# A change to a kernel

A Trainium2 kernel in raw Bass. Each change is traced through the code before it is run; then its result is given, and at the end why.

## The inputs

From the reference program:

~~~python
D_MODEL = 1024
BATCH = 1
SEQ = 1024
DEPTH = 2
DEC_BATCH = 8
DEC_SEQ = 4
PAST_LEN = 2048
PAGE_SIZE = 128
N_EVEN = (DEPTH + 1) // 2
N_ODD = DEPTH // 2
H_A = 8
Q_LORA = 384
KV_LORA = 256
QK_NOPE = 64
QK_ROPE = 32
V_HEAD = 64
W_A = H_A * V_HEAD
ROPE_THETA = 10000.0
MLA_SCALE = (QK_NOPE + QK_ROPE) ** -0.5
ATTN_BLOCK = 128
W_B = 512
NB_B = 8
BD_B = W_B // NB_B
CONV_W = 4
LRU_C = 8.0
H_C = 4
DH_C = 128
W_C = H_C * DH_C
MLSTM_CHUNK = 128
G_D = 4
W_D = 512
CHUNK_D = 128
N_MEM = 256
H_M = 4
DH_M = 64
W_M = H_M * DH_M
NORM_EPS = 1e-6
DEEPNORM_ALPHA = (2 * DEPTH) ** 0.25
DEEPNORM_BETA = (8 * DEPTH) ** -0.25
EVEN_SPLITS = (Q_LORA, KV_LORA, QK_ROPE, W_A, W_B, W_B, W_M, W_M)
IN_EVEN = Q_LORA + KV_LORA + QK_ROPE + W_A + 2 * W_B + 2 * W_M
OUT_EVEN = W_A + W_B + W_M
ODD_SPLITS = (W_C, W_C, W_C, H_C, H_C, W_C, W_C, W_D, W_D, W_D, W_M, W_M)
IN_ODD = 5 * W_C + 2 * H_C + 3 * W_D + 2 * W_M
OUT_ODD = W_C + W_D + W_M
~~~

The reference program's inputs, by name, type and shape:

~~~text
x_prompt: float32 [1, 1024, 1024]
x_sample: float32 [8, 4, 1024]
cache_mla_latent: float32 [1, 160, 128, 256]
cache_mla_krope: float32 [1, 160, 128, 32]
state_lru_h: float32 [1, 8, 512]
state_lru_conv: float32 [1, 8, 3, 512]
state_mlstm_c: float32 [1, 8, 4, 128, 128]
state_mlstm_n: float32 [1, 8, 4, 128]
state_mlstm_m: float32 [1, 8, 4]
cache_mem_k: float32 [2, 8, 256, 4, 64]
cache_mem_v: float32 [2, 8, 256, 4, 64]
page_table: int32 [8, 16]
mem_prompt: float32 [1, 256, 1024]
w_in_even: float32 [1, 1024, 2720]
mla_q_norm: float32 [1, 384]
mla_kv_norm: float32 [1, 256]
w_uq: float32 [1, 384, 768]
w_uk: float32 [1, 256, 8, 64]
w_uv: float32 [1, 256, 8, 64]
lru_conv_w: float32 [1, 4, 512]
lru_conv_b: float32 [1, 512]
lru_wa: float32 [1, 8, 64, 64]
lru_ba: float32 [1, 512]
lru_wx: float32 [1, 8, 64, 64]
lru_bx: float32 [1, 512]
lru_lambda: float32 [1, 512]
w_out_even: float32 [1, 1280, 1024]
w_in_odd: float32 [1, 1024, 4616]
mlstm_b_if: float32 [1, 8]
sg_ln_g: float32 [1, 512]
sg_ln_b: float32 [1, 512]
sg_w: float32 [1, 4, 128, 128]
sg_b: float32 [1, 4, 128]
w_out_odd: float32 [1, 1280, 1024]
w_mem_k: float32 [2, 1024, 256]
w_mem_v: float32 [2, 1024, 256]
ln_g: float32 [2, 1024]
ln_b: float32 [2, 1024]
~~~

## The kernel

This version passes the check below. Parts that the changes do not touch are left out, as marked.

~~~python
from contextlib import ExitStack
from collections import namedtuple
import numpy as np
import concourse.bass as bass
from concourse import mybir
ALU = mybir.AluOpType
ACT = mybir.ActivationFunctionType
F32 = mybir.dt.float32
F32R = mybir.dt.float32r
I32 = mybir.dt.int32
AX_X = mybir.AxisListType.X
P = 128
D = 1024
T = 1024
NB, TS = 8, 4
SM = NB * TS
TOK = T + SM
CH = 352
NCH = TOK // CH
KX = D // P
KM = 10
NT = T // P
H, NOPE, ROPE, LAT = 8, 64, 32, 256
QD = NOPE + ROPE
# ... lines 25 to 27 left out
NMEM, HM, DM = 256, 4, 64
# ... lines 29 to 44 left out
G_OUT0 = Group(0, 22, 8, "res", 0, "w_out0", 0, KM)
# ... lines 46 to 56 left out
G_OUT1 = Group(1, 67, 8, "res", 0, "w_out1", 0, KM)
# ... lines 58 to 67 left out
STEPS = [(t, c) for c in range(NCH) for t in range(KX)]
SLOTS_IN1 = [(30, 0), (30, 1), (31, 0), (31, 1), (30, 2), (31, 2)] + slots_of(range(32, 67))
Z_KEYS = SLOTS_IN0 + [(0, t, c) for t, c in STEPS] + SLOTS_IN1 + [(1, t, c) for t, c in STEPS]
ZI = {key: 7 + n for n, key in enumerate(Z_KEYS)}
W_OUT, W_IN1 = (22, 83), 46
USES = ([Use(TILES[t].w, TILES[t].wt, KX) for t in range(22)] + [Use("w_out0", t, KM) for t, c in STEPS]
        + [Use(TILES[t].w, TILES[t].wt, KX) for t in range(30, 67)] + [Use("w_out1", t, KM) for t, c in STEPS])
def use_of(t):
    return t if t < 22 else W_IN1 + t - 30
def done_with(u):
    if u < 22:
        return ZI[(u, 2)]
    if u < W_IN1:
        return ZI[(0, *STEPS[u - W_OUT[0]])]
    if u < W_OUT[1]:
        return ZI[(30 + u - W_IN1, 2)]
    return ZI[(1, *STEPS[u - W_OUT[1]])]
class Steps:
    def __init__(self, eng, sem):
        self.eng, self.sem, self.n = eng, sem, 0
    def mark(self, ins):
        self.n += 1
        ins.then_inc(self.sem, 1)
    def settle(self):
        self.eng.wait_ge(self.sem, self.n)
    def then(self, ins):
        self.mark(ins)
        self.settle()
V_QN, V_KVN, V_CW, V_CB, V_BA, V_BX, V_LAM = 0, 3, 5, 21, 25, 29, 33
V_LNG, V_LNB, V_BI, V_BF, V_M0, NVEC = 37, 53, 69, 70, 71, 72
def build(nc, x, o):
    with ExitStack() as ctx:
# ... lines 100 to 102 left out
        at = {}
        def place(name, shape, offset, dt=F32):
            size = int(np.prod(shape[1:])) * 4
            assert offset % 32 == 0 and offset + size <= END, (name, offset, size)
            at[name] = offset + (size + 31) // 32 * 32
            return nc.alloc_sbuf_tensor_at(name, shape, dt, offset=offset)
        cursor = [BASE]
        def keep(name, shape, dt=F32):
            t = place(name, shape, cursor[0], dt)
            cursor[0] = at[name]
# ... lines 113 to 117 left out
        eps = keep("eps", [P, 1])
# ... lines 119 to 124 left out
        vm = keep("vm", [P, 2, NMEM])
        kmT = keep("kmT", [P, 2, NMEM])
        table = keep("table", [1, NB * NPG], I32)
        W0 = cursor[0]
        wslot = KM * P * 4
        w_raw = place("w_raw", [P, 2, KM * P], W0)
        w_hi = place("w_hi", [P, 2, KM * P], W0 + 2 * wslot, F32R)
        w_lo = place("w_lo", [P, 2, KM * P], W0 + 4 * wslot, F32R)
        S0 = W0 + 2 * wslot
# ... lines 134 to 140 left out
        mx = place("mx", [P, KM, TOK], M0)
        mx_lo = place("mx_lo", [P, KM, TOK], M0, F32R)
        Z0 = M0 + KM * ROWS
        z = place("z", [P, 13, TOK], Z0)
        z1 = place("z1", [P, 14, TOK], Z0)
        mx_hi = place("mx_hi", [P, KM, TOK], Z0, F32R)
# ... lines 147 to 149 left out
        ln_sq = place("ln_sq", [P, KX, CH], at["x_res"])
        ln_sum = place("ln_sum", [P, 2, CH], at["ln_sq"])
        assert at["ln_sum"] <= Z0 + 14 * ROWS
        cursor[0] = S0
        rq = place("rq", [P, TOK], S0)
        cursor[0] = S0 + 2 * ROWS
# ... lines 156 to 161 left out
        qs = keep("qs", [P, 2, NB, H, TS])
        qsr = keep("qsr", [P, NB, H, TS])
        km0 = place("km0", [P, 2, KM * P], S0)[:, :, D:D + NMEM]
        w_mem0 = place("w_mem0", [P, KX, 512], Z0 + 9 * ROWS)
        w_mem1 = place("w_mem1", [P, KX, 512], at["memT1"])
        km1 = place("km1", [P, 2, NMEM], at["w_mem1"])[:, :, :]
# ... lines 168 to 176 left out
        wr = place("wr", [P, 2, 3 * P], at["wh"])
        assert at["wr"] <= S0 and cursor[0] <= X0 + 2 * KX * ROWS
        cursor[0] = X0
        page01 = keep("page", [P, 2, 4, 4, LAT])
# ... lines 181 to 184 left out
        sp_acc = keep("sp_acc", [P, LAT])
# ... lines 186 to 188 left out
        assert cursor[0] <= X0 + 2 * KX * ROWS
        page2 = place("page2", [P, 4, 4, LAT], Z0 + 10 * ROWS)
        pages = [page2[:, :], page01[:, 0], page01[:, 1]]
        ropeT0 = place("ropeT0", [P, 512], at["page2"])
# ... lines 193 to 200 stand in the diff
        xs = place("xs", [P, 4, NB, 7], at["vm"] - 2048)
        c0s = place("c0s", [P, 4, NB, 3], at["xs"])
        assert at["c0s"] <= at["kmT"]
        cursor[0] = Z0 + 15 * ROWS
# ... lines 205 to 213 left out
        cursor[0] = S0 + 2 * ROWS
# ... lines 215 to 218 left out
        assert cursor[0] <= at["rope_b"]
# ... lines 220 to 227 left out
        assert cursor[0] <= M0 + 8 * ROWS and at["km1"] <= M0 + 7 * ROWS
# ... lines 229 to 234 left out
        assert cursor[0] <= Z0 + 14 * ROWS
# ... lines 236 to 239 left out
        assert cursor[0] <= Z0 + 12 * ROWS
        bn = place("bn", [P, 6], Z0 + 15 * ROWS)
        bn2 = place("bn2", [P, 2], at["bn"])
# ... lines 243 to 245 left out
        def in_hole(n, *shapes):
            cursor[0] = hole(n)
            out = [keep(name, shape) for name, shape in shapes]
            assert cursor[0] <= W0 + (n + 1) * wslot
# ... lines 250 to 258 left out
        ns = place("ns", [P, HC, NB], at["cs"])
        assert at["ns"] <= Z0 + 12 * ROWS
# ... lines 261 to 272 left out
        assert cursor[0] <= M0 + 8 * ROWS
# ... lines 274 to 287 left out
        assert cursor[0] <= M0 + 8 * ROWS
        s_vx = place("s_vx", [SM, 2, NB, P], Z0 + 4 * ROWS + 8192)
        ps = ctx.enter_context(nc.psum_tensor("ps", [P, 8, 512], F32))
# ... lines 291 to 302 left out
        v_step, a_step, g_step, p_step = sem("v_step"), sem("a_step"), sem("g_step"), sem("p_step")
# ... lines 304 to 321 left out
        gout_done = sem("gout_done")
# ... lines 323 to 336 left out
        o_ready = sem("o_ready")
        o_done = sem("o_done")
# ... lines 339 to 343 left out
        l96_in = sem("l96_in")
        ltm_z, ltm_ev = sem("ltm_z"), sem("ltm_ev")
        ss_z = sem("ss_z")
# ... lines 347 to 350 left out
        ss_o = sem("ss_o")
        ss_acc = sem("ss_acc")
        ol_ready, olT_z, olT_ev, ya_z, ya_done = (sem(n) for n in ("ol_ready", "olT_z", "olT_ev", "ya_z", "ya_done"))
# ... lines 354 to 361 left out
        mxs_ready = sem("mxs_ready")
# ... lines 363 to 392 left out
        def bank(b, rows=P, n=512, r0=0):
# ... lines 394 to 400 left out
        def act_hi(act, u):
            n = USES[u].k * P
            act.wait_ge(w_in[u % 2], 16 * (u // 2 + 1))
            if u >= 2:
                act.wait_ge(z_ready, done_with(u - 2))
            act.activation(w_hi[:, u % 2, 0:n], w_raw[:, u % 2, 0:n], ACT.Copy).then_inc(w_hi_ready, 1)
        def dve_lo(dve, u):
            n = USES[u].k * P
            dve.wait_ge(w_hi_ready, u + 1)
            dve.tensor_tensor(w_lo[:, u % 2, 0:n], w_raw[:, u % 2, 0:n], w_hi[:, u % 2, 0:n],
                              ALU.subtract).then_inc(w_split, 1)
# ... lines 412 to 422 left out
        def dve_slot(dve, v, t, c):
# ... lines 424 to 429 left out
            out = (z, z1)[tile.layer] if tile.kind == "copy" else mx
            out = out[:, tile.dst, chunk(c)] if not tile.one else mx[0:8, 7, chunk(c)]
            if tile.kind == "copy":
                ins = dve.tensor_copy(out, zz[0:8] if tile.one else zz)
            elif tile.kind == "silu":
                ins = dve.tensor_tensor(out, sig[:, c, :], zz, ALU.mult)
            elif tile.kind == "mulsilu":
                v.then(dve.tensor_tensor(out, out, sig[:, c, :], ALU.mult))
                ins = dve.tensor_tensor(out, out, zz, ALU.mult)
            elif tile.kind == "mul":
                dve.wait_ge(sg_done, min(NT + 1, 3 * (t - 30) + c - CHUNK1 - 17))
                ins = dve.tensor_tensor(out, out, zz, ALU.mult)
            else:
                ins = dve.tensor_tensor(out, out, sig[:, c, :], ALU.mult)
            ins.then_inc(z_free, 1)
# ... lines 445 to 463 left out
        BANK_FREE = {(30, 0): ZI[(0, *STEPS[18])], (30, 1): ZI[(0, *STEPS[19])], (30, 2): ZI[(0, *STEPS[20])],
                     (31, 0): ZI[(0, *STEPS[21])], (31, 1): ZI[(0, *STEPS[22])], (31, 2): ZI[(0, *STEPS[23])]}
# ... lines 466 to 471 left out
        def sp_steps(sp, l):
            sp_use(sp, W_OUT[l])
            for n in range(len(STEPS)):
                if n + 1 < len(STEPS):
                    sp_use(sp, W_OUT[l] + n + 1)
                sp_residual(sp, l, n)
# ... lines 478 to 484 stand in the diff
            if n >= 2:
                sp.wait_ge(z_free, ZI[(l, *STEPS[n - 2])])
            src = (x["xT"], x1d)[l][:, t, chunk(c)]
            sp.dma_start(x_res[:, n % 2, :], src).then_inc(xr_in[n % 2], 16)
        def pe_step(pe, l, n):
            t, c = STEPS[n]
            u = W_OUT[l] + n
            pe.wait_ge(w_split, u + 3)
            if l == 1 and n < NCH:
                pe.wait_ge(z_free, ZI[(66, n)])
            else:
                pe.wait_ge(z_free, ZI[(l, t, c)] - 6)
            if l == 1 and n == NCH:
                pe.wait_ge(vd_ev, NT + 1)
                pe.wait_ge(sg_done, NT + 1)
            if l == 1 and t == 0:
                pe.wait_ge(mxs_ready, HI_BEFORE[1] + KM + c)
            out = bank(n % 6, n=CH)
            for k in range(KM):
                kk = slice(k * P, k * P + P)
                pe.matmul(out, w_hi[:, u % 2, kk], mx_hi[:, k, chunk(c)], start=(k == 0), stop=False)
                pe.matmul(out, w_hi[:, u % 2, kk], mx_lo[:, k, chunk(c)], start=False, stop=False)
                mm = pe.matmul(out, w_lo[:, u % 2, kk], mx_hi[:, k, chunk(c)], start=False, stop=(k == KM - 1))
            mm.then_inc(z_ready, 1)
        def dve_step(dve, v, l, n):
            t, c = STEPS[n]
            dve.wait_ge(z_ready, ZI[(l, t, c)])
            dve.wait_ge(xr_in[n % 2], 16 * (12 * l + n // 2 + 1))
            dve.scalar_tensor_tensor(res[:, t, chunk(c)], x_res[:, n % 2, :], ALPHA, bank(n % 6, n=CH),
                                     ALU.mult, ALU.add).then_inc(z_free, 1)
            if t:
                dve.wait_ge(z_free, ZI[(l, t, c)])
                total = ln_sum[:, c % 2, :]
                first = res[:, 0, chunk(c)] if t == 1 else total
                if t >= 2:
                    dve.wait_ge(ln_a, (KX - 1) * (NCH * l + c) + t - 1)
                dve.tensor_tensor(total, first, res[:, t, chunk(c)], ALU.add).then_inc(ln_a, 1)
# ... lines 522 to 532 left out
        HI_BEFORE = (0, KM + 1)
        def mx_part(buf, l, n):
# ... lines 535 to 537 left out
            return buf[:, MX_ORDER1[n], :] if n < KM - 1 else buf[:, MX_ORDER1[KM - 1], chunk(n - KM + 1)]
        def act_mx_hi(act, l, n):
            if l == 0:
                if n == 0:
                    act.wait_ge(o_done, len(PARTS))
                    act.wait_ge(ms_done, 8)
                elif n == 6:
                    act.wait_ge(z_out, 32)
            elif n == 0:
                act.wait_ge(lstm_done, 1)
                act.wait_ge(vd_z, NT + 1)
            elif n == 4:
                act.wait_ge(st_out, 64)
                act.wait_ge(z_free, ZI[(58, 2)])
            elif n == 6:
                act.wait_ge(sg_done, NT + 1)
                act.wait_ge(z_free, ZI[(65, 2)])
            elif n >= KM - 1:
                act.wait_ge(z_free, ZI[(66, n - KM + 1)])
            act.activation(mx_part(mx_hi, l, n), mx_part(mx, l, n), ACT.Copy).then_inc(hi_ready, 1)
        def dve_mx_lo(dve, l, n):
            dve.wait_ge(hi_ready, HI_BEFORE[l] + n + 1)
            dve.tensor_tensor(mx_part(mx_lo, l, n), mx_part(mx, l, n), mx_part(mx_hi, l, n),
                              ALU.subtract).then_inc(mxs_ready, 1)
        def act_out_projection(act, l):
            if l == 0:
# ... lines 564 to 570 stand in the diff
                    act_hi(act, W_IN1)
                for c, piece in norm_at(NORM_ACT, n):
                    pieces(c, piece)
            if l == 0:
                act_hi(act, W_IN1 + 1)
            for c, piece in LEFT_ACT:
                pieces(c, piece)
        def dve_out_projection(dve, v, l):
            if l == 0:
                dve.wait_ge(hi_ready, KM + 1)
# ... lines 581 to 587 stand in the diff
                    dve_lo(dve, W_IN1)
                for c, piece in norm_at(NORM_DVE, n):
                    pieces(c, piece)
                dve_step(dve, v, l, n)
            if l == 0:
                dve_lo(dve, W_IN1 + 1)
# ... lines 594 to 602 stand in the diff
            pe_norm(pe, l, NCH - 1, "sum")
            if l == 0:
                pe_tiles(pe, [(30, 0)])
            pe_norm(pe, l, NCH - 1, "square")
            if l == 0:
# ... lines 608 to 613 left out
        LAST, A_TILES = NCH - 1, 5
# ... lines 615 to 640 left out
        def dve_norm_pieces(dve, v, l):
            def piece(c, what):
# ... lines 643 to 662 left out
                elif what == "root":
                    dve.wait_ge(ln_r, n + 1)
                    v.then(dve.reciprocal(root, root))
                elif what == "scale1" and c == LAST:
# ... lines 667 to 671 left out
                    v.settle()
# ... lines 673 to 684 left out
        def act_norm_pieces(act, l):
            out = x_next if l == 0 else res
            def piece(c, what):
# ... lines 688 to 694 left out
                elif what == "root":
                    act.wait_ge(ln_v, n + 1)
                    act.activation(ln_sq[:, 0, :], bank(7, n=CH), ACT.Sqrt, scale=1.0 / D,
                                   bias=eps[:, 0:1]).then_inc(ln_r, 1)
                elif what.startswith("affine"):
                    act.wait_ge(ln_n, 2 * n + h + 1)
                    for m in range(4 * h, A_TILES if h and c == LAST else 4 * h + 4):
# ... lines 702 to 704 left out
                elif l == 0:
                    if h and c == LAST:
# ... lines 707 to 712 left out
        def order_of_units():
            for p in range(H // 2):
# ... lines 715 to 722 left out
        UNITS, PARTS, PART_OF, HEAD_UNIT, pos, owner = [], [], [], [], 0, [-1] * 4
        for n, (h, q) in enumerate(order_of_units()):
# ... lines 725 to 730 left out
            if h is None or h % 2 == 0:
                PARTS.append(Part(None if h is None else h // 2, q, nk // P, n, n if h is None else n + 1))
            PART_OF.append(len(PARTS) - 1)
# ... lines 734 to 737 left out
        assert all(n in ISSUE[-1] + ISSUE[n - 1] + ISSUE.get(n - 2, []) for n in range(1, len(UNITS)))
        LAST_HEAD_PART = max(g for g, w in enumerate(PARTS) if w.p is not None)
# ... lines 740 to 745 left out
        def part_done_at(n):
            return PART_OF[n - 1] if n and PARTS[PART_OF[n - 1]].second == n - 1 else None
# ... lines 748 to 757 left out
        M_NEG, M_SUM, M_REC, M_TOP = range(4)
# ... lines 759 to 761 left out
        def piece_of(i):
# ... lines 763 to 765 left out
            p = max(p for p in range(H // 2) if PAIR_PIECE[p] <= i)
# ... lines 767 to 770 left out
        def pe_attention(pe, between):
            def scores(n):
# ... lines 773 to 775 left out
                if u.h is None:
                    for h in range(HM):
                        r = (h % 2) * 64
                        mm = pe.matmul(head_scores(u, h), z[r:r + 64, Z_QM + h // 2, u.q * P:u.q * P + P],
                                       kmT[r:r + 64, h // 2, :], start=True, stop=True)
# ... lines 781 to 801 left out
            def output(g):
                w = PARTS[g]
                pe.wait_ge(pt_ev, FILLS[w.second][1])
                if g:
                    pe.wait_ge(o_done, g)
                if w.p is None:
                    for t in range(2):
                        for kt in range(2):
                            for r in range(2):
                                h = 2 * t + r
                                pe.matmul(ps[64 * r:64 * r + 64, 6, t * P:t * P + P], vm[:, kt, h * 64:h * 64 + 64],
# ... lines 813 to 821 left out
                    mm.then_inc(o_ready, 1)
# ... lines 823 to 834 left out
                mm.then_inc(o_ready, 1)
# ... lines 836 to 844 left out
            output(len(PARTS) - 1)
        def act_attention(act, between):
            def exps(n):
                u = UNITS[n]
                act.wait_ge(mx_ready, n + 1)
                if u.h is None:
                    b = u.q % 2
                    for h in range(HM):
                        ins = act.activation(probs[:, n % 2, NMEM * h:NMEM * h + NMEM], head_scores(u, h), ACT.Exp,
                                             bias=mst[:, b, M_NEG, h:h + 1], scale=MEM_SCALE,
                                             accum_out=mst[:, b, M_SUM, h:h + 1])
                    ins.then_inc(p_ready, 1)
# ... lines 857 to 859 left out
            def evacuate(n):
                u = UNITS[n]
                for f in range(*FILLS[n]):
                    act.wait_ge(pt_z, f + 1)
                    if n >= 4:
                        act.wait_ge(o_ready, PART_OF[n - 4] + 1)
# ... lines 866 to 876 left out
        def dve_attention(dve, v, between):
            def maxima(n):
                u = UNITS[n]
                dve.wait_ge(sc_ready, n + 1)
                if u.h is None:
                    top = mst[:, u.q % 2, M_TOP, :]
                    for r in range(2):
                        v.mark(dve.tensor_reduce(top.rearrange("p (t r) -> p t r", r=2)[:, :, r],
                                                 bank(u.bank + r).rearrange("p (t n) -> p t n", t=2), AX_X, ALU.max))
                    v.settle()
                    dve.tensor_scalar(mst[:, u.q % 2, M_NEG, :], top, -MEM_SCALE, None, ALU.mult).then_inc(mx_ready, 1)
                    return
                s = scores_of(u)
                diag = s[:, u.q * P:u.nk]
                v.then(dve.tensor_tensor(diag, diag, masks[:, 0, :], ALU.add))
                v.then(dve.tensor_reduce(stat[:, 12 + n % 4:13 + n % 4], s, AX_X, ALU.max))
                dve.tensor_scalar(stat[:, n % 4:n % 4 + 1], stat[:, 12 + n % 4:13 + n % 4],
                                  -MLA_SCALE, None, ALU.mult).then_inc(mx_ready, 1)
            def invert(n):
                dve.wait_ge(p_ready, n + 1)
                if UNITS[n].h is None:
                    b = UNITS[n].q % 2
                    dve.reciprocal(mst[:, b, M_REC, :], mst[:, b, M_SUM, :]).then_inc(pn_ready, 1)
                else:
                    dve.reciprocal(stat[:, 8 + n % 4:9 + n % 4], stat[:, 4 + n % 4:5 + n % 4]).then_inc(pn_ready, 1)
            def into_mx(g):
                w = PARTS[g]
                dve.wait_ge(o_ready, g + 1)
# ... lines 905 to 911 left out
                dve.tensor_tensor(out, out, rec, ALU.mult).then_inc(o_done, 1)
# ... lines 913 to 949 left out
        def act_memory(act, l, m):
            b = (4, 5)[l]
            act.wait_ge(mem_z, 3 * l + m + 1)
            if m < 2:
                act.activation(kms[l][:, m, :], ps[:, b + m, 0:NMEM], ACT.Copy).then_inc(mem_ev, 1)
                act.activation(vm[:, m, :], ps[:, b + m, NMEM:512], ACT.Copy).then_inc(mem_ev, 1)
            else:
                act.activation(flat(kmT[:, :, :]), bank((4, 7)[l]), ACT.Copy).then_inc(mem_ev, 1)
        def out_memory(q, l):
            q.wait_ge(mem_ev, 5 * l + 4)
            q.dma_start(o["mem_k"][l].rearrange("(m p) n -> p m n", p=P), kms[l]).then_inc(km_out, 16)
            q.dma_start(o["mem_v"][l].rearrange("(m p) n -> p m n", p=P), vm[:, :, :]).then_inc(gout_done, 16)
# ... lines 962 to 980 left out
        def act_rms(act, n):
            w, c = RMS[n]
            act.wait_ge(ss_ready, n + 1)
            act.activation((rs_kv, rs_q)[w][:, c, :], bank(4 + n % 2, n=CH), ACT.Sqrt, scale=1.0 / (LAT, QL)[w],
                           bias=eps[:, 0:1]).then_inc(rs_ready, 1)
# ... lines 986 to 1027 left out
        def act_in0_side(act, a, s):
# ... lines 1029 to 1033 left out
            if s in (18, 27):
                w = (18, 27).index(s)
                act.wait_ge(z_free, ZI[((5, 8)[w], 2)])
                for n, t in enumerate(RMS_TILES[w]):
                    act.activation(mx[:, (5, 7)[w] + n, :], z[:, t, :], ACT.Square).then_inc(sq_ready, 1)
# ... lines 1039 to 1062 left out
        def dve_conv_edges(dve, v):
# ... lines 1064 to 1070 left out
            v.settle()
# ... lines 1072 to 1074 left out
        def dve_conv(dve, v, i, half):
# ... lines 1076 to 1084 left out
            for n in ((2,), (1, 0))[half]:
                k = 3 - n
                v.mark(dve.scalar_tensor_tensor(samples, xs[:, j, :, n:n + 4], tap(n), samples, ALU.mult, ALU.add))
                ins = dve.scalar_tensor_tensor(dst[:, k:T], src[:, 0:T - k], tap(n), dst[:, k:T], ALU.mult, ALU.add)
                if n:
                    v.then(ins)
                else:
                    ins.then_inc(conv_ready, 1)
                    dve.wait_ge(conv_ready, i + 1)
                    v.settle()
        def dve_lru(dve, v, i, step):
# ... lines 1096 to 1104 left out
            else:
# ... lines 1106 to 1116 left out
                v.settle()
                dve.tensor_copy(stat[:, 29 + 9 * j:37 + 9 * j].unsqueeze(2), h5[:, :, 4:5]).then_inc(lru_done, 1)
                dve.wait_ge(lru_done, i + 1)
        def dve_in0_side(dve, v, s):
            if s == 5:
# ... lines 1122 to 1128 left out
                v.settle()
# ... lines 1130 to 1141 left out
            if s in (45, 48, 51, 54):
                j = (s - 45) // 3
                dve.wait_ge(z_free, ZI[(14 + j, 2)])
                dve.tensor_tensor(mx[:, 4 + j, :], mx[:, 4 + j, :], z[:, Z_XC + j, :], ALU.mult).then_inc(lru_mul, 1)
        def head_scores1(h):
            return ps[:, 3 + h % 2, NMEM * (h // 2):NMEM * (h // 2) + NMEM]
        def pe_block_scores1(pe, b):
# ... lines 1149 to 1154 left out
            for h in range(HM):
                r = (h % 2) * 64
                mm = pe.matmul(head_scores1(h), z1[r:r + 64, Z1_QM + h // 2, b * P:b * P + P], kmT[r:r + 64, h // 2, :],
# ... lines 1158 to 1170 left out
        def pe_block_out1(pe, b):
# ... lines 1172 to 1174 left out
            for t in range(2):
                for kt in range(2):
                    for r in range(2):
                        h = 2 * t + r
                        pe.matmul(ps[64 * r:64 * r + 64, 6, t * P:t * P + P], vm[:, kt, h * 64:h * 64 + 64],
# ... lines 1180 to 1187 left out
        def act_block_exps1(act, b):
# ... lines 1189 to 1191 left out
            for h in range(HM):
                ins = act.activation(p1[:, h, :], head_scores1(h), ACT.Exp, bias=mst[:, b % 2, M_NEG, h:h + 1],
                                     scale=MEM_SCALE, accum_out=mst[:, b % 2, M_SUM, h:h + 1])
            ins.then_inc(ma_p, 1)
# ... lines 1196 to 1202 left out
        def dve_block_maxima1(dve, v, b):
# ... lines 1204 to 1208 left out
            v.settle()
            dve.tensor_scalar(mst[:, b % 2, M_NEG, :], top, -MEM_SCALE, None, ALU.mult).then_inc(ma_m, 1)
        def dve_block_invert1(dve, b):
            dve.wait_ge(ma_p, b + 1)
            dve.reciprocal(mst[:, b % 2, M_REC, :], mst[:, b % 2, M_SUM, :]).then_inc(ma_n, 1)
        def dve_block_into1(dve, v, b):
            dve.wait_ge(ma_o, b + 1)
            out = mx[:, 8:10, b * P:b * P + P]
# ... lines 1217 to 1285 left out
        def dve_ms_normalise(dve, v, l):
            for g in range(2):
                c = 16 + 4 * g
                dve.wait_ge(ms_p, 2 * l + g + 1)
                v.then(dve.reciprocal(stat[:, c + 3:c + 4], stat[:, c + 1:c + 2]))
                dve.tensor_scalar(mp[l][:, g, :], mp[l][:, g, :], stat[:, c + 3:c + 4], None, ALU.mult).then_inc(ms_n, 1)
        def dve_ms_output(dve, v, l):
            dve.wait_ge(ms_oT, l + 1)
            for g in range(2):
                for t in range(2):
                    for r in range(2):
                        out = mx[64 * r:64 * r + 64, 8 + t, T + 16 * g:T + 16 * g + 16].rearrange(
# ... lines 1298 to 1304 left out
        MS_AT = {name: 50 + n for n, name in enumerate(
            ("scores", "maxima", "exps", "normalise", "turn", "evacuate", "values", "copy", "back", "output"))}
        def pe_between(pe, n):
# ... lines 1308 to 1311 left out
            elif n == MS_AT["values"]:
# ... lines 1313 to 1315 left out
        def act_between(act, n):
            if n == MS_AT["exps"]:
                act_ms_exps(act, 0)
            elif n == MS_AT["evacuate"]:
                act_ms_evacuate(act, 0)
# ... lines 1321 to 1327 stand in the diff
            elif n == MS_AT["normalise"]:
                dve_ms_normalise(dve, v, 0)
            elif n == MS_AT["output"]:
                dve_ms_output(dve, v, 0)
        EV = [(g, i) for g in range(2) for i in range(-1, 4)]
        COL_M, COL_NB, COL_S, COL_C = 20, 22, 24, 26
        def col(c):
            return stat[:, c:c + 1]
# ... lines 1336 to 1344 left out
        def pe_mla_sample(pe):
            def rows_of(t, g, j):
                return t[:, 4 * g + j, :, :].rearrange("p h t -> p (h t)")
            def turn(e):
# ... lines 1349 to 1351 left out
                for w in range(8):
                    n = 8 * r + w
                    if w in (0, 4):
                        pe.wait_ge(pg_in[r % 3][w // 4], 128 * (r // 3 + 1))
                    if n >= 3:
                        pe.wait_ge(pgT_ev[(n - 3) % 2], (n - 3) // 2 + 1)
                    b = UNIT_BANKS[n % 3]
                    for q in range(2):
                        for k in range(2):
                            mm = pe.transpose(ps[:, b, (2 * k + q) * P:(2 * k + q + 1) * P],
                                              pages[r % 3][:, 2 * (w % 2) + q, w // 2, k * P:k * P + P],
                                              ident[:, :])
                    mm.then_inc(pgT_z, 1)
            def scores(e):
# ... lines 1366 to 1368 left out
                if i < 0:
                    for k in range(3):
                        for j in range(4):
# ... lines 1372 to 1375 left out
                            else:
                                mm = pe.matmul(out, rows_of(qsr[0:ROPE], g, j), z[0:ROPE, Z_KR, T:TOK],
                                               start=False, stop=True, skip_group_check=True)
                    mm.then_inc(ss_z, 1)
# ... lines 1380 to 1387 left out
                for j in range(4):
                    rr = slice(32 * j, 32 * j + 32)
                    mm = pe.matmul(ps[rr, e % 2, :], rows_of(qsr[rr], g, j), ropeT[real(e) % 3][rr, :], start=False, stop=True,
                                   skip_group_check=True)
                mm.then_inc(ss_z, 1)
# ... lines 1393 to 1403 left out
            def values(e):
                g, i = EV[e]
                pe.wait_ge(ss_pTe, e + 1)
                if e >= 1:
                    pe.wait_ge(ss_acc, e)
                n = 1 if i < 0 else 4
                for q in range(n):
                    for j in range(4):
                        out = ps[32 * j:32 * j + 32, 5, 0:LAT]
                        if i < 0:
                            mm = pe.matmul(out, sp_selfT[:, 32 * j:32 * j + 32], lat_tm[:, :], start=True, stop=True)
                        else:
                            mm = pe.matmul(out, sp_pT[:, e % 2, q, 32 * j:32 * j + 32],
                                           pages[real(e) % 3][:, q, j, 0:LAT], start=(q == 0), stop=(q == 3),
                                           skip_group_check=True)
                mm.then_inc(ss_o, 1)
            def values_out(g):
                pe.wait_ge(ol_ready, g + 1)
                if g:
                    pe.wait_ge(ya_done, g)
                for k in range(2):
                    mm = pe.transpose(ps[:, 7, P + k * P:2 * P + k * P], sp_acc[:, k * P:k * P + P], ident[:, :])
                mm.then_inc(olT_z, 1)
                pe.wait_ge(olT_ev, g + 1)
                if g == 0:
                    pe.wait_ge(tbl_in, 48)
                for h in range(H):
                    r = (h % 2) * 64
                    for k in range(2):
                        mm = pe.matmul(ps[r:r + 64, 7, (h // 2) * 16:(h // 2) * 16 + 16].rearrange(
                                           "p (j t) -> p j t", t=TS),
                                       w_uv[:, k, h, :],
                                       olT[:, k, :].rearrange("p (j h t) -> p j h t", j=4, h=H)[:, :, h, :],
                                       start=(k == 0), stop=(k == 1))
                mm.then_inc(ya_z, 1)
# ... lines 1439 to 1441 left out
            mm.then_inc(ltm_z, 1)
            pe.wait_ge(ltm_ev, 1)
            pe.wait_ge(l96_in, 1)
            scores(0)
# ... lines 1446 to 1457 stand in the diff
            def units(e):
                if EV[e][1] < 0:
                    return
                first = 8 * real(e)
                for n in range(first, first + 8, 2):
                    act.wait_ge(pgT_z, n + 1)
                    act.activation(unit_out(n), unit_in(n), ACT.Copy).then_inc(pgT_ev[0], 1)
            def exps(e):
                g, i = EV[e]
                act.wait_ge(ss_m, e + 1)
                if i >= 0:
                    a_steps.mark(act.activation(col(COL_C + e % 2), col(COL_M + (e - 1) % 2), ACT.Exp,
                                                bias=col(COL_NB + e % 2), scale=MLA_SCALE))
                out = sp_self[:, :] if i < 0 else sp_p[:, e % 2, :]
                act.activation(out, ps[:, e % 2, 0:out.shape[1]], ACT.Exp, bias=col(COL_NB + e % 2),
                               scale=MLA_SCALE, accum_out=col(COL_S + e % 2)).then_inc(ss_p, 1)
            def evacuate(e):
                g, i = EV[e]
                act.wait_ge(ss_pT, e + 1)
                if e >= 2:
                    act.wait_ge(ss_o, e - 1)
                if i < 0:
                    act.activation(sp_selfT[:, :], ps[0:SM, 4, 0:P], ACT.Copy).then_inc(ss_pTe, 1)
                else:
                    act.activation(flat(sp_pT[:, e % 2, :, :]), bank(4), ACT.Copy).then_inc(ss_pTe, 1)
            a_steps = act_steps[0]
            exps(0)
# ... lines 1485 to 1504 stand in the diff
                first = 8 * real(e)
                for n in range(first + 1, first + 8, 2):
                    dve.wait_ge(pgT_z, n + 1)
                    dve.tensor_copy(unit_out(n), unit_in(n)).then_inc(pgT_ev[1], 1)
            def maxima(e):
                g, i = EV[e]
                dve.wait_ge(ss_z, e + 1)
                if e >= 2:
                    dve.wait_ge(ss_p, e)
                if i < 0:
                    s = ps[:, e % 2, 0:SM]
                    v.then(dve.tensor_tensor(s, s, selfmask[:, g, :], ALU.add))
                    v.then(dve.tensor_reduce(col(COL_M + e % 2), s, AX_X, ALU.max))
                else:
                    v.then(dve.tensor_reduce(col(2), bank(e % 2), AX_X, ALU.max))
                    v.then(dve.tensor_tensor(col(COL_M + e % 2), col(2), col(COL_M + (e - 1) % 2), ALU.max))
                dve.tensor_scalar(col(COL_NB + e % 2), col(COL_M + e % 2), -MLA_SCALE, None,
                                  ALU.mult).then_inc(ss_m, 1)
            def accumulate(e):
                g, i = EV[e]
                dve.wait_ge(ss_o, e + 1)
                if i < 0:
                    if g:
                        dve.wait_ge(olT_z, g)
                    v.mark(dve.tensor_copy(col(3), col(COL_S + e % 2)))
                    ins = dve.tensor_copy(sp_acc[:, :], ps[:, 5, 0:LAT])
                else:
                    v.mark(dve.scalar_tensor_tensor(col(3), col(3), col(COL_C + e % 2), col(COL_S + e % 2),
                                                    ALU.mult, ALU.add))
                    ins = dve.scalar_tensor_tensor(sp_acc[:, :], sp_acc[:, :], col(COL_C + e % 2),
                                                   ps[:, 5, 0:LAT], ALU.mult, ALU.add)
# ... lines 1536 to 1563 stand in the diff
                pe.wait_ge(lstm_done, 1)
                pe.wait_ge(sl_c, HC)
            elif n >= 2:
                pe.wait_ge(vd_ev, n - 1)
            rows = P if n < NT else SM
# ... lines 1569 to 1583 left out
        def act_chunk_roots(act, g):
            act.wait_ge(vd_n, stats_count(3 * g + 2))
            whole = min(3 * g + 3, NT)
            ins = act.activation(stat[:, 18 + 3 * g:18 + whole], stat[:, 9 + 3 * g:9 + whole], ACT.Sqrt, bias=eps[:, 0:1])
            if g == 2:
                ins = act.activation(stat[0:SM, 26:27], stat[0:SM, 17:18], ACT.Sqrt, bias=eps[0:SM, 0:1])
            ins.then_inc(vd_rs, 1)
# ... lines 1591 to 1600 left out
        def dve_chunk_scale(dve, v, n):
# ... lines 1602 to 1606 left out
            v.then(dve.reciprocal(stat[0:rows, 18 + n:19 + n], stat[0:rows, 18 + n:19 + n]))
# ... lines 1608 to 1634 left out
        def dve_chunk_out(dve, v, n):
# ... lines 1636 to 1645 left out
            out = mx[:, 4:8, n * P:n * P + w]
# ... lines 1647 to 1654 left out
        def dve_gates_scan(dve, v):
# ... lines 1656 to 1661 left out
            v.settle()
            dve.tensor_tensor_scan(g_m[:, P:GW], g_i[:, P:GW], g_i[:, P:GW], vec[0:SM, V_M0:V_M0 + 1],
                                   ALU.max, ALU.max).then_inc(ga_v, 1)
        def dve_gates_chunks(dve, v):
# ... lines 1666 to 1669 left out
            v.settle()
# ... lines 1671 to 1674 left out
            v.settle()
# ... lines 1676 to 1680 left out
        def dve_gates_exponents(dve, v):
# ... lines 1682 to 1691 left out
            v.settle()
# ... lines 1693 to 1800 left out
        def dve_lstm_parts(dve, v, c):
            dve.wait_ge(ml_abs, c + 1)
            v.then(dve.tensor_tensor(m_d[:, :], m_d[:, :], g_eT[:, c:HC * NT:NT], ALU.max))
            dve.reciprocal(m_r[:, :], m_d[:, :]).then_inc(ml_r, 1)
# ... lines 1805 to 1816 left out
        def dve_lstm_gate(dve, h):
            dve.wait_ge(ml_o, NT)
            dve.tensor_tensor(mx[:, h, 0:T], mx[:, h, 0:T], z1[:, Z1_V + h, 0:T], ALU.mult).then_inc(ml_o, 1)
# ... lines 1820 to 1986 left out
        def act_in1_side(act, a, s):
# ... lines 1988 to 2024 left out
            if 10 <= n < 16:
                act_mx_hi(act, 1, n - 10)
            elif s >= 107:
                if s >= 108:
                    act_mx_hi(act, 1, KM - 1 + s - 108)
                if s == 107:
                    for m in (6, 7, 8):
                        act_mx_hi(act, 1, m)
        def dve_in1_side(dve, v, s):
# ... lines 2034 to 2105 left out
            if 10 <= n < 16:
                dve_mx_lo(dve, 1, n - 10)
            elif s >= 108:
                if s == 108:
                    for m in (6, 7, 8):
                        dve_mx_lo(dve, 1, m)
                dve_mx_lo(dve, 1, KM - 1 + s - 108)
# ... lines 2113 to 2118 left out
        def _(sp):
# ... lines 2120 to 2147 left out
            sp.wait_ge(rope_ready, H)
# ... lines 2149 to 2152 left out
            for r in range(8):
# ... lines 2154 to 2162 left out
                elif r == 1:
                    sp.wait_ge(o_ready, LAST_HEAD_PART + 1)
                elif r >= 3:
                    sp.wait_ge(ss_o, 5 * ((r - 3) // 4) + 2 + (r - 3) % 4)
                for j in range(4):
                    for q in range(4):
# ... lines 2169 to 2175 stand in the diff
                if u == 72:
                    sp.wait_ge(ml_a, 3 * NT)
                    sp.wait_ge(ml_c, 4 * NT + 2)
                    sp.dma_start(cs[:, :, :, :], x["mc0"]).then_inc(cs_in, 16)
                    sp.dma_start(ns[:, :, :], x["mn0"]).then_inc(cs_in, 16)
                sp_use(sp, u)
                if u == 48:
                    sp.wait_ge(z_free, ZI[(0, *STEPS[-1])])
# ... lines 2184 to 2204 left out
        def _(gp):
            n_out = [0]
            def store(dst, src):
                gp.dma_start(dst, src).then_inc(gout_done, 16)
# ... lines 2209 to 2230 left out
            gp.dma_start(o["kr"], z[0:32, Z_KR, :]).then_inc(z_out, 16)
            gp.wait_ge(tbl_in, 32)
            gp.wait_ge(prep_z, N_PIECES)
            for r in range(8):
# ... lines 2235 to 2241 stand in the diff
                        table[0:1, n:n + 4], engines=[mybir.EngineType.Pool], min_val=0, max_val=NPHYS - 1,
                        skip_runtime_bounds_check_because="a page table holds numbers of pages")
                    for q in range(4):
                        gp.dma_start(ropeT[r % 3][32 * j:32 * j + 32, q * P:q * P + P],
                                     x["cache_rope"][bass.ds(four[q], 1), :, :].rearrange(
                                         "a c p -> (a c) p")).then_inc(rp_in[r % 3], 16)
            for c in range(NCH):
                gp.wait_ge(ln_y, rows_before(c + 1))
                if c == LAST:
# ... lines 2251 to 2253 left out
            gp.dma_start(gates_d, mx[0:8, 7, :]).then_inc(if_out, 16)
# ... lines 2255 to 2310 left out
            gp.wait_ge(gout_done, n_out[0])
        @block.scalar
        def _(act):
            a = Steps(act, a_step)
            act_steps.append(a)
            for n in range(len(X_PARTS)):
                act_x_hi(act, n)
                if n == 0:
                    act_hi(act, 0)
            for t, c in SLOTS_IN0:
                if c == 0 and t < 21:
                    act_hi(act, t + 1)
                act_slot(act, t, c)
                act_in0_side(act, a, 3 * t + c)
            def evacuate_piece(i):
# ... lines 2326 to 2328 left out
                if what == "r":
                    if p:
                        act.wait_ge(rope_ready, 4)
                    ins = act.activation(rq[:, chunk(j)], bank(b, n=CH), ACT.Copy)
                elif what in "qk":
                    buf, cols, n = (qT, chunk(j), CH) if what == "q" else (kT, slice(512 * j, 512 * j + 512), 512)
                    act.activation(buf[0:64, s, cols], ps[0:64, b, 0:n], ACT.Copy)
                    ins = act.activation(buf[64:P, s + 1, cols], ps[64:P, b, 0:n], ACT.Copy)
                elif what == "v":
                    ins = act.activation(flat(vh[:, p % 2, 4 * j:4 * j + 4, :]), bank(b), ACT.Copy)
                else:
                    ins = act.activation(qs[:, :, :, 2 * p + j, :], ps[:, b, 0:64].rearrange(
                        "p (k b t) -> p k b t", k=2, t=TS), ACT.Copy)
                ins.then_inc(prep_ev, 1)
# ... lines 2343 to 2350 left out
            act_hi(act, use_of(32))
            for t, c in SLOTS_IN1[6:]:
                if c == 0:
                    act_hi(act, use_of(t) + 1)
# ... lines 2355 to 2358 left out
        def _(dve):
# ... lines 2360 to 2363 left out
            v.then(dve.memset(eps[:, :], EPS))
            for n in range(len(X_PARTS)):
                dve_x_lo(dve, n)
                if n == 0:
                    dve_lo(dve, 0)
# ... lines 2369 to 2372 left out
            for t, c in SLOTS_IN0:
                if c == 0 and t < 21:
                    dve_lo(dve, t + 1)
# ... lines 2376 to 2387 left out
            for s in range(4):
                r = 64 * (1 - s % 2)
                v.mark(dve.tensor_copy(kT[r:r + ROPE, s, :], raw[:, 0:T]))
            v.settle()
            dve.tensor_copy(col(1), eps[:, 0:1]).then_inc(kr_ready, 1)
# ... lines 2393 to 2400 left out
            def rope_sum(h):
                r, j = 64 * (1 - h % 2), 32 * (h % 4)
                q = qT[r:r + ROPE, h % 4, :]
                dve.tensor_tensor(q, rope_a[j:j + ROPE, :], rope_b[j:j + ROPE, :], ALU.add).then_inc(rope_ready, 1)
                dve.wait_ge(rope_ready, h + 1)
                v.then(dve.tensor_copy(qsr[0:ROPE, :, h, :], q[:, T:TOK].rearrange("p (b t) -> p b t", t=TS)))
# ... lines 2407 to 2426 left out
            dve_lo(dve, use_of(32))
            for t, c in SLOTS_IN1[6:]:
# ... lines 2429 to 2432 left out
                if c == 0:
                    dve_lo(dve, use_of(t) + 1)
# ... lines 2435 to 2534 left out
        KX, P, 512).transpose(1, 0, 2) for l in range(2)])
# ... lines 2536 to 2580 left out
def kernel(**inputs):
# ... lines 2582 to 2585 left out
    ins = {k: nc.dram_tensor(f"in_{k}", v.shape, mybir.dt.from_np(v.dtype), kind="ExternalInput").ap()
# ... lines 2587 to 2608 left out
~~~

## The check

Each version is built for the chip and then run in the instruction-level simulator with its race detector on. The run must end, and the outputs must be finite and agree with the reference within bounds. A version can fail by a data race, a semaphore race, a deadlock, NaN or inf, wrong values, a read of memory that it has not written, or a refusal by the build. The simulator fills memory that was never written with NaN and refuses most reads of bytes that still belong to an earlier tile.

## Change 1, to the kernel above

~~~diff
--- before.py
+++ after.py
@@ -193,8 +193,9 @@
         ropeT1 = place("ropeT1", [P, 512], at["ropeT0"])
         assert at["ropeT1"] <= Z0 + 15 * ROWS
         ropeT = [ropeT0, ropeT1, ropeT2]
-        w_uv = place("w_uv", [P, 2, H, 64], S0 + 5120)
-        lat_tm = place("lat_tm", [SM, LAT], at["w_uv"])
+        w_uv = place("w_uv", [P, 2, H, 64], at["vm"] - 2048)
+        assert at["w_uv"] <= at["kmT"]
+        lat_tm = place("lat_tm", [SM, LAT], S0 + 9216)
         assert at["lat_tm"] <= S0 + 10240
         w_ukT = place("w_ukT", [P, H // 2, LAT], Z0 + 14 * ROWS)
         lru_w = place("lru_w", [P, 4, KM * P], S0)[:, :, D:D + 2 * P]
@@ -478,7 +479,7 @@
         def sp_residual(sp, l, n):
             t, c = STEPS[n]
             if l == 0:
-                sp.wait_ge(ya_done, 2)
+                sp.wait_ge(ss_o, 9)
             elif n == 0:
                 sp.wait_ge(sg_done, NT + 1)
                 sp.wait_ge(cv_out, 16)
@@ -564,7 +565,7 @@
                 act.wait_ge(ya_done, 2)
                 act.activation(mx_hi[:, 0:4, T:TOK], mx[:, 0:4, T:TOK], ACT.Copy).then_inc(hi_ready, 1)
             pieces = act_norm_pieces(act, l)
-            for n in range(len(STEPS)):
+            for n in range(3 if l == 0 else 0, len(STEPS)):
                 if n + 1 < len(STEPS):
                     act_hi(act, W_OUT[l] + n + 1)
                 elif l == 0:
@@ -581,7 +582,7 @@
                 dve.tensor_tensor(mx_lo[:, 0:4, T:TOK], mx[:, 0:4, T:TOK], mx_hi[:, 0:4, T:TOK],
                                   ALU.subtract).then_inc(mxs_ready, 1)
             pieces = dve_norm_pieces(dve, v, l)
-            for n in range(len(STEPS)):
+            for n in range(3 if l == 0 else 0, len(STEPS)):
                 if n + 1 < len(STEPS):
                     dve_lo(dve, W_OUT[l] + n + 1)
                 elif l == 0:
@@ -594,9 +595,9 @@
             for c, piece in LEFT_DVE:
                 pieces(c, piece)
         def pe_out_projection(pe, l):
-            if l == 0:
-                pe.wait_ge(mxs_ready, HI_BEFORE[1])
-            for n in range(len(STEPS)):
+            for n in range(3 if l == 0 else 0, len(STEPS)):
+                if l == 0 and n == KX * LAST:
+                    pe.wait_ge(mxs_ready, HI_BEFORE[1])
                 pe_step(pe, l, n)
                 for c, piece in norm_at(NORM_PE, n):
                     pe_norm(pe, l, c, piece)
@@ -1321,7 +1322,12 @@
             elif n == MS_AT["copy"]:
                 act_ms_values(act, 0)
         def dve_between(dve, v, n):
-            if n == 46:
+            if n == 44:
+                for q in (1, 2, 3):
+                    v.mark(dve.tensor_copy(qsr[32 * q:32 * q + 32, :, :, :], qsr[0:ROPE, :, :, :]))
+                v.settle()
+                dve.tensor_copy(col(1), eps[:, 0:1]).then_inc(l96_in, 1)
+            elif n == 46:
                 dve_qbd(dve, v, 0)
             elif n == MS_AT["maxima"]:
                 dve_ms_maxima(dve, v, 0)
@@ -1446,12 +1452,22 @@
             for e in range(10):
                 if e + 1 < 10:
                     turn(e + 1)
+                if e in (4, 9):
+                    values(e - 1)
+                if e == 9:
+                    pe.wait_ge(mxs_ready, KM)
+                    pe_step(pe, 0, 0)
                 transposes(e)
+                if e and e not in (4, 9):
+                    values(e - 1)
                 if e + 1 < 10:
                     scores(e + 1)
-                values(e)
-                if e in (4, 9):
-                    values_out(e // 5)
+                if e == 5:
+                    values_out(0)
+            pe_step(pe, 0, 1)
+            values(9)
+            pe_step(pe, 0, 2)
+            values_out(1)
         def act_mla_sample(act):
             act.wait_ge(ltm_z, 1)
             act.activation(lat_tm[:, :], ps[0:SM, 7, 0:LAT], ACT.Copy).then_inc(ltm_ev, 1)
@@ -1485,20 +1501,22 @@
             for e in range(10):
                 if e + 1 < 10:
                     units(e + 1)
+                if e == 9:
+                    act_hi(act, W_OUT[0] + 1)
                 evacuate(e)
-                act_mx_hi(act, 0, e)
-                if e + 1 < 10:
+                if e < 9:
+                    act_mx_hi(act, 0, e)
                     exps(e + 1)
                 if e == 8:
+                    act_mx_hi(act, 0, 9)
                     act_hi(act, W_OUT[0])
-                if e in (4, 9):
-                    act.wait_ge(olT_z, e // 5 + 1)
+                if e == 9:
+                    act_hi(act, W_OUT[0] + 2)
+                    act_hi(act, W_OUT[0] + 3)
+                if e in (5, 9):
+                    act.wait_ge(olT_z, e // 5 + e // 9)
                     act.activation(flat(olT[:, :, :]), ps[:, 7, P:3 * P], ACT.Copy).then_inc(olT_ev, 1)
         def dve_mla_sample(dve, v):
-            for q in (1, 2, 3):
-                v.mark(dve.tensor_copy(qsr[32 * q:32 * q + 32, :, :, :], qsr[0:ROPE, :, :, :]))
-            v.settle()
-            dve.tensor_copy(col(1), eps[:, 0:1]).then_inc(l96_in, 1)
             def units(e):
                 if EV[e][1] < 0:
                     return
@@ -1536,28 +1554,42 @@
                 ins.then_inc(ss_acc, 1)
                 dve.wait_ge(ss_acc, e + 1)
                 v.settle()
+            def finish(g):
+                v.then(dve.reciprocal(col(3), col(3)))
+                dve.tensor_scalar(sp_acc[:, :], sp_acc[:, :], col(3), None, ALU.mult).then_inc(ol_ready, 1)
+            def out_of(g):
+                dve.wait_ge(ya_z, g + 1)
+                for r in range(2):
+                    out = mx[64 * r:64 * r + 64, 0:4, T + 16 * g:T + 16 * g + 16]
+                    ins = dve.tensor_tensor(out, out, ps[64 * r:64 * r + 64, 7, 0:64].rearrange(
+                        "p (m c) -> p m c", m=4), ALU.mult)
+                    if r == 0:
+                        v.mark(ins)
+                ins.then_inc(ya_done, 1)
             maxima(0)
-            for e in range(10):
-                if e + 1 < 10:
-                    units(e + 1)
+            for e in range(9):
+                units(e + 1)
                 dve_mx_lo(dve, 0, e)
-                if e + 1 < 10:
-                    maxima(e + 1)
-                accumulate(e)
+                if e:
+                    accumulate(e - 1)
+                if e == 5:
+                    finish(0)
+                maxima(e + 1)
+                if e == 5:
+                    out_of(0)
                 if e == 8:
+                    dve_mx_lo(dve, 0, 9)
                     dve_lo(dve, W_OUT[0])
-                if e in (4, 9):
-                    g = e // 5
-                    v.then(dve.reciprocal(col(3), col(3)))
-                    dve.tensor_scalar(sp_acc[:, :], sp_acc[:, :], col(3), None, ALU.mult).then_inc(ol_ready, 1)
-                    dve.wait_ge(ya_z, g + 1)
-                    for r in range(2):
-                        out = mx[64 * r:64 * r + 64, 0:4, T + 16 * g:T + 16 * g + 16]
-                        ins = dve.tensor_tensor(out, out, ps[64 * r:64 * r + 64, 7, 0:64].rearrange(
-                            "p (m c) -> p m c", m=4), ALU.mult)
-                        if r == 0:
-                            v.mark(ins)
-                    ins.then_inc(ya_done, 1)
+            accumulate(8)
+            dve_lo(dve, W_OUT[0] + 1)
+            dve_step(dve, v, 0, 0)
+            dve_lo(dve, W_OUT[0] + 2)
+            dve_step(dve, v, 0, 1)
+            accumulate(9)
+            finish(1)
+            dve_lo(dve, W_OUT[0] + 3)
+            dve_step(dve, v, 0, 2)
+            out_of(1)
         def pe_chunk_turn(pe, n):
             if n == 0:
                 pe.wait_ge(z_free, ZI[(56, 2)])
@@ -2169,7 +2201,8 @@
                         sp.dma_start(pages[r % 3][:, q, j, :],
                                      x["cache_mla"][bass.ds(numbers[j][q], 1), :, :].rearrange(
                                          "a p c -> (a p) c")).then_inc(pg_in[r % 3][j // 2], 16)
-                if r == 0:
+                if r == 2:
+                    sp.wait_ge(o_ready, len(PARTS))
                     sp.dma_start(w_uv[:, :, :, :], x["w_uv"]).then_inc(tbl_in, 16)
             sp_steps(sp, 0)
             for u in range(W_IN1, W_OUT[1]):
@@ -2235,7 +2268,7 @@
                 if r == 2:
                     gp.wait_ge(o_ready, LAST_HEAD_PART + 1)
                 elif r >= 3:
-                    gp.wait_ge(ss_o, 5 * ((r - 3) // 4) + 2 + (r - 3) % 4)
+                    gp.wait_ge(ss_z, 5 * ((r - 3) // 4) + 2 + (r - 3) % 4)
                 for j in range(4):
                     n = (4 * (r // 4) + j) * NPG + 4 * (r % 4)
                     _, four = nc.values_load_multi_w_load_instructions(
~~~

### Trace

1. Hunks in order.
- `w_uv` moves from `S0 + 5120` to `at["vm"] - 2048`; `lat_tm` is written as `S0 + 9216`.
- `sp_residual` at l=0 waits `ss_o` 9 instead of `ya_done` 2.
- The ACT, DVE and PE projection loops start at n=3 for l=0; the PE wait on `HI_BEFORE[1]` moves to n=16.
- The `qsr` replication, with its write of `col(1)` and `l96_in`, moves to `dve_between` n=44.
- PE sample loop: `values` lags one trip; steps 0 to 2 are interleaved on banks 0, 1, 2.
- ACT: `act_hi` 23 to 25 and `act_mx_hi` 9 come earlier.
- DVE: `accumulate` lags; `finish`, `out_of`, `dve_lo` 23 to 25 and three `dve_step`s are interleaved.
- SP: the `w_uv` load moves to r=2 behind `o_ready`.
- GpSimd: the ropeT wait moves from `ss_o` to `ss_z`.

2. Space. `w_uv` is 2*8*64*4 = 4096 bytes. `vm` and `kmT` are 2048 bytes each and adjacent, so it ends exactly at `at["kmT"]`. `lat_tm` keeps its address, 5120+4096 = 9216, and ends at 10240. Both asserts hold.

3. Does the `w_uv` load hit live `vm` or `kmT`? PE reads both in attention, and `o_ready` at `len(PARTS)` follows the last `output`. The Trainium skill says matmuls complete in program order, so PE readers are finished. The other reader is `q.dma_start(o["mem_v"][l]..., vm[:, :, :]).then_inc(gout_done, 16)`. `o_ready` says nothing about that DMA, and no printed SP line waits on `gout_done`. The waits in lines 2120 to 2162 are left out, so this stays open.

4. Slot 1 of `w_hi` spans S0+5120 to S0+10240 and covers `lat_tm`, read by `values(0)` and `values(5)`. `act_hi(23)` runs at e=9, after `evacuate(8)` waited `ss_o` 7, that is `values(6)`. The read is past. The old `w_uv` bytes there are no longer used.

5. Does `x_res` overwrite a live page? `ln_sum` ends within Z0+14 rows, which fits `x_res` near Z0+10 rows, where `page2` lies. `page2` serves r=0, 3, 6, and r=6 is e=8. `values(8)` gives `ss_o` 9, exactly the new wait. r=7 uses `page01[:, 0]`.

6. PSUM for the early steps. Step 0 takes bank 0, last scored at e=8. `values(8)` waits `ss_pTe` 9, set by ACT after `exps(8)`, so bank 0 has been read. Step 1 takes bank 1 after `transposes(9)`, which consumes the output of `exps(9)`. Step 2's bank 2, if it is a unit bank, was evacuated before `scores(9)` could use its keys. Bank 4 stays with the transposes and bank 5 with the values.

7. Deadlock at the tail. DVE at e=8: `accumulate(7)`, `maxima(9)`, `dve_mx_lo` 9 (`mxs_ready` = 10), `dve_lo(22)`. PE at e=9: `values(8)` needs `ss_acc` 8, available; step 0 needs `mxs_ready` 10 and `w_split` 25. DVE then runs `accumulate(8)`, `dve_lo(23)` and step 0.
ACT runs `act_hi(23)`, `evacuate(9)`, then `act_hi(24)` on step 0's `z_ready` and `act_hi(25)` on step 1's. PE step 1 needs `dve_lo(23)`; `values(9)` needs `ss_acc` 9; step 2 needs `dve_lo(24)`. SP issues use 24 after split 22 and use 25 after split 23. `olT_z` is awaited at 5//5+0 = 1 and 9//5+1 = 2. Every wait has a producer ahead of it.

8. The group change at e=5: PE does `transposes(5)`, `values(4)`, `scores(6)`, `values_out(0)`. DVE does `accumulate(4)`, `finish(0)`, `maxima(6)`, `out_of(0)`. ACT does `exps(6)`, then `olT`. `accumulate(5)` on the next trip waits `olT_z` 1. No cycle.

9. Do lagging accumulations lose their columns? `exps(e+1)` writes the parity of `COL_S` that `accumulate(e-1)` reads. `maxima(e+1)` is issued after `accumulate(e-1)` settles, and `exps(e+1)` waits `ss_m`. Ordered. `sp_pT[e%2]` is guarded by `ss_o` e-1.

10. ropeT: r=3 waits `ss_z` 2 = `scores(1)`, which read r=0; r=6 waits 5 = `scores(4)`; r=7 waits 7 = `scores(6)`. ropeT is read only by scores, so the weaker wait suffices.

11. `mx_hi` at columns T:TOK is needed only from chunk 2 (704 to 1055), n=16 = KX*LAST, where PE waits. Steps 0 to 2 read columns 0 to 351.

12. `dve_step` now writes `res[:, 0..2, 0:352]` before `values(9)` ends. The address of `res` is left out; an overlap with `page01` or `sp_acc` cannot be decided here.

13. The moved `tensor_copy(col(1), eps[:, 0:1])`. At its old place attention was over. At n=44 attention is running, and `col(1)` is `stat[:, 1:2]`. `maxima(n)` writes `stat[:, n % 4:n % 4 + 1]` as the negated maximum, then raises `mx_ready`, so column 1 belongs to units 41, 45, 49. The scores of unit 45 are issued at trip 43 or 44 by the `ISSUE` assertion. If `maxima(45)` precedes `dve_between(44)`, DVE overwrites column 1 while ACT may still read it as the bias of `exps(45)`.
Nothing in the moved block waits on `p_ready` for unit 45; `v.settle()` covers only DVE. A shifted bias would cancel in the softmax as long as the exponentials stay finite, so the failure would likely be the unordered access. The trip order in lines 913 to 949 and the kind of unit 45 are left out.

14. The source `qsr[0:ROPE]` must hold all eight heads by n=44. `rope_sum` writes it on the same queue, but its trips are left out; `dve_qbd` at 46 suggests that preparation is complete.

15. Weighing: the interleaving closes on counts, banks and waits. Two new accesses have no printed ordering: the copy into a column of the live `stat` ring at n=44, and the `w_uv` load over `vm` beside the `mem_v` store. Both would be data races, and the stat column is met first. Hidden schedule lines could still close them, so the forecast is a likely but uncertain data race.

Verdict before the run: it fails with a data race (chance of passing: 42 in 100).

### Result

The version failed with a data race.

~~~text
PsumBankConflict: PSUM bank conflict (core 0): PE WRITE(ps) and the earlier DVE READ(ps) both use PSUM bank 6, partitions 0-31, and nothing orders them: the earlier instruction is DVE instruction #644 and engine PE is only synchronized with DVE instructions through #642.
Prior Instruction I-5645 : DVE TensorTensor wait:S[v_step]>=301 out=[dt.float32@mx_70_set+9344:[[10560, 128], [1056, 2], [1, 128]]] in=[dt.float32@mx_70_set+9344:[[10560, 128], [1056, 2], [1, 128]], dt.float32@ps_set+3328:[[4096, 128], [1, 256]]] op=AluOpType.mult  update:S[o_done]++1
Current Instruction I-10875 :  PE Matmult out=[dt.float32@ps_set+3072:[[4096, 128], [1, 128]]] in=[dt.float32@ident_49_set:[[128, 128], [1, 128]], dt.float32@page2_111_set+256:[[4096, 128], [1, 128]]] start_tensor_calc=True stop_tensor_calc=True is_transpose=True tile_size=(128, 128) tile_position=(0, 0) 
~~~

## Trying a fix

DVE instruction #644 updates `o_done`: output offset 9344 = 8*1056+896 is query block 7 of the memory rows, and input 3328 = 6*512+256 lies in bank 6. PE is synchronized with DVE only through #642. The PE write at 3072, reading `page2` at 256, is `turn` with w=2. `output(g)` waits only `o_done` g, so PE learns of no last `into_mx`. Formerly `l96_in` rose in `dve_mla_sample`, behind attention on DVE's queue. Moving it to n=44 removed that order. PE must wait for all `len(PARTS)` products. Beside the `l96_in` wait, before `scores(0)`, the whole sample loop regains the lost order; ACT's `act_mx_hi(act, 0, 0)` already has this wait. No other printed `l96_in` wait exists.

~~~diff
--- before.py
+++ after.py
@@ -1449,4 +1449,5 @@
             pe.wait_ge(ltm_ev, 1)
             pe.wait_ge(l96_in, 1)
+            pe.wait_ge(o_done, len(PARTS))
             scores(0)
             for e in range(10):
~~~

`o_done` reaches `len(PARTS)` only after the last bank 6 read, and PE has issued every `output` before the sample loop, so the wait closes the conflict without a cycle. No space or count changes. What remains is what this stop may have hidden: the `vm` overwrite beside the `mem_v` store, early `res` writes at an unprinted address, and the `col(1)` write at n=44. A pass is somewhat more likely than not. Chance of passing: 69 in 100.

The patched version failed with a data race.

~~~text
RaceCondition: Single-core race (core 0)
WRITE(w_uv_114) without proper synchronization with prior op READ(vm_60) that updates gout_done to 64, but this WRITE only waited on gout_done >= 48. Both are SDMA packets (numbered per (queue, engine) ring, over the whole run, in the order their producers registered them): prior is packets on SWDGE queue 0 (qPoolDynamic) engines 0,1,2,3,4,5,6,7,8,9,10,11,12,13,14,15 (#16 on engine 0); current is packets on HWDGE queue of SP (qSPDynamicHW) engines 0,1,2,3,4,5,6,7,8,9,10,11,12,13,14,15 (#92 on engine 0): different DMA queues, and nothing but a waited semaphore orders packets across queues. Reme [cut]
[cut]
~~~

### A second try, on top of the first

The bank 6 conflict is gone; a second fault, which it hid and step 3 left open, now shows. The rest of the message is cut. The prior READ is `out_memory`'s store of `vm`, on the Pool queue, whose completion brings `gout_done` to 64. The WRITE is SP's `w_uv` load, which knows only 48. The change put `w_uv` at `at["vm"] - 2048`, the first byte of `vm`, and `o_ready` counts PE's work, not this store. SP must wait for `gout_done` 64 before the load. The known 48 covers the three earlier increments. The same overlap with `kmT` has only PE readers in the printed lines, ordered by `o_ready`.

~~~diff
--- before.py
+++ after.py
@@ -2205,4 +2205,5 @@
                 if r == 2:
                     sp.wait_ge(o_ready, len(PARTS))
+                    sp.wait_ge(gout_done, 64)
                     sp.dma_start(w_uv[:, :, :, :], x["w_uv"]).then_inc(tbl_in, 16)
             sp_steps(sp, 0)
~~~

The load then follows the full completion of the store. The stores behind `ln_y` need residual loads that SP issues after this wait, so their increments are ordered after it. A fifth `gout_done` increment in lines 2209 to 2230 would make the count a semaphore race. The early `res` writes and the `col(1)` copy could still hide a fault. A pass is somewhat more likely than not. Chance of passing: 64 in 100.

The patched version passed the check.

The run confirms both waits in the simulator; the patched version was not run on a chip, and only the first line was run without the other, where the second fault stopped it. They cure both faults, but the first adds more order than needed: `scores(0)` and units 0 and 1 also wait for the last `into_mx`, as they did through `l96_in` before change 1. A wait inside `turn` at n=2 would be narrower. That 64 is a sound count rested on left-out lines; the pass agrees. The sentence of the second try on a fifth `gout_done` increment is too strict: such an increment races only if it is ordered neither after the wait nor after the four that the wait counts.

## Why change 1 failed

The rule, from the message and the Trainium skill's PSUM page, is that two engines on one bank and quadrant need an order. Before change 1 the late `l96_in` gave it, since its DVE increment followed all of attention.

For the second fault, nothing but a waited semaphore orders packets across queues, as the second message says. Before change 1 the load of `w_uv` did not touch `vm`.

A chip could be harmed by the first fault: overlap raises `PSUM_COLLISION` and gives wrong reads. The transpose named writes columns 0 to 127, which this read does not use; the two k=1 transposes of the same unit write columns 256 to 511, and one that ran ahead of the read would overwrite columns still to be read. How often this would happen was not measured.

The trace in hindsight. Right outcome, but the fault reported first was missed: step 13 favoured the copy into `col(1)`, never bank 6. Step 1 noted the moved `l96_in`, but no step noted the ordering lost with it. Step 6 checked banks 0, 1, 2, 4 and 5, not the unit bank 6 that `turn(1)` writes.

Step 15's "the stat column is met first" is false: bank 6 is reported, and the patched version keeps that copy and passes, so the simulator found no race there. Its count of two accesses without a printed ordering leaves out the transpose into bank 6. Step 13's "trip 43 or 44 by the `ISSUE` assertion" does not follow: the assertion allows `ISSUE[-1]` too.

Step 3's doubt about `vm` was justified: the second run reports that very race, and `gout_done` 64 closes it. Step 12 names one tile too many: `dve_step` of step 2 follows `accumulate(9)`, which waits for `values(9)` through `ss_o` 10, so only `res[:, 0..1, 0:352]` can be written before `values(9)` ends. Its open point about `res` showed no fault in the passing run. Steps 3, 12 and 13 rested on left-out lines.

To carry over. When a semaphore increment moves earlier on its queue, list every access that its wait also ordered, here the last PSUM read before the next writer of that bank, and find the line that orders each one now. When a buffer moves, do the same for every read and write of its new bytes, DMA stores included.
